# A change to a kernel

A Trainium2 kernel in raw Bass. Each change is traced through the code before it is run; then its result is given, and at the end why.

## The inputs

From the reference program:

~~~python
D_MODEL = 1024
BATCH = 1
SEQ = 512
DEPTH = 2
N_MIXERS = 2
N_GLA = (DEPTH + 1) // 2
N_POOL = DEPTH // 2
EPS = 1e-6
D_FF = 2816
GLA_HEADS = 4
GLA_KD = D_MODEL // 2
GLA_VD = D_MODEL
GLA_DK = GLA_KD // GLA_HEADS
GLA_DV = GLA_VD // GLA_HEADS
GATE_RANK = 16
GATE_TAU = 16.0
CHUNK = 64
POOL_WINDOWS = (2, 4, 8, 16)
POOL_GROUPS = len(POOL_WINDOWS)
POOL_GC = D_MODEL // POOL_GROUPS
MEM_LEN = 256
X_HEADS = 4
X_DH = D_MODEL // X_HEADS
kernel_name = "hybrid_gla_pool_macaron_memxattn"
_drawn_inputs = setup_inputs
def setup_inputs(seed: int = 0) -> dict:
    key = jax.random.key(seed)
    ks = iter(jax.random.split(key, 40))
    def nrm(shape, fan_in):
        return jax.random.normal(next(ks), shape, jnp.float32) * (fan_in ** -0.5)
    def gain(shape):
        return 1.0 + 0.02 * jax.random.normal(next(ks), shape, jnp.float32)
    def small(shape):
        return 0.01 * jax.random.normal(next(ks), shape, jnp.float32)
    D = D_MODEL
    return {
        "x": jax.random.normal(next(ks), (BATCH, SEQ, D), jnp.float32),
        "mem": jax.random.normal(next(ks), (BATCH, MEM_LEN, D), jnp.float32),
        "n_ffn1": gain((DEPTH, D)),
        "ffn1_w_gu": nrm((DEPTH, D, 2 * D_FF), D),
        "ffn1_w_down": nrm((DEPTH, D_FF, D), D_FF),
        "n_mix": gain((DEPTH, D)),
        "gla_w_in": nrm((N_GLA, D, 2 * GLA_KD + 2 * GLA_VD), D),
        "gla_w_g1": nrm((N_GLA, D, GATE_RANK), D),
        "gla_w_g2": nrm((N_GLA, GATE_RANK, GLA_KD), GATE_RANK),
        "gla_b_g": small((N_GLA, GLA_KD)),
        "gla_onorm": gain((N_GLA, GLA_DV)),
        "gla_w_out": nrm((N_GLA, GLA_VD, D), GLA_VD),
        "pool_w": nrm((N_POOL, POOL_GROUPS, POOL_GC, POOL_GC), POOL_GC),
        "pool_b": small((N_POOL, POOL_GROUPS, POOL_GC)),
        "pool_scale": gain((N_POOL, D)),
        "n_xattn": gain((DEPTH, D)),
        "n_mem": gain((DEPTH, D)),
        "x_w_q": nrm((DEPTH, D, D), D),
        "x_w_kv": nrm((DEPTH, D, 2 * D), D),
        "x_w_o": nrm((DEPTH, D, D), D),
        "n_ffn2": gain((DEPTH, D)),
        "ffn2_w_gu": nrm((DEPTH, D, 2 * D_FF), D),
        "ffn2_w_down": nrm((DEPTH, D_FF, D), D_FF),
        "n_final": gain((D,)),
    }
def setup_inputs(seed=0):
    import zlib
    import numpy as np
    out = dict(_drawn_inputs(seed))
    spreads = {}
    factors = {'n_ffn1': 4.032,
     'gla_b_g': 8.0,
     'gla_onorm': 5.109,
     'pool_b': 8.0,
     'pool_scale': 19.359,
     'n_xattn': 8.0,
     'n_mem': 8.0,
     'n_ffn2': 6.351,
     'n_final': 8.442}
    for name, (base, spread) in spreads.items():
        noise = np.random.default_rng([zlib.crc32(name.encode()), seed]).standard_normal(out[name].shape)
        drawn = base * np.exp(spread * noise) if base else spread * noise
        out[name] = __import__('jax').numpy.asarray(drawn.astype(out[name].dtype))
    for name, factor in factors.items():
        out[name] = (out[name] * factor).astype(out[name].dtype)
    return out
~~~

## The kernel

This version passes the check below. Parts that the changes do not touch are left out, as marked.

~~~python
from collections import namedtuple
from contextlib import ExitStack
import concourse.bass as bass
from concourse import mybir
F32 = mybir.dt.float32
F32R = mybir.dt.float32r
I32 = mybir.dt.int32
ALU = mybir.AluOpType
ACT = mybir.ActivationFunctionType
AX_X = mybir.AxisListType.X
P = 128
KB = 1024
def trunk(nc, io, out):
    _, SEQ, D = io.x.shape
    MEM = io.mem.shape[1]
    D_FF = io.ffn1_w_down.shape[1]
    T = SEQ // P
# ... lines 18 to 26 left out
    MT = MEM // P
# ... lines 28 to 33 left out
    at, slot_end, slot_rows = {}, [], []
# ... lines 35 to 37 left out
        at[name] = Place(len(slot_end), placed["parts"], placed["outs"])
# ... lines 39 to 46 left out
        for pair in range(C // 2):
            for g, (_, rows) in enumerate(GROUPS):
                place(("down", n, pair, g), 2, 2 if g == len(GROUPS) - 1 else 0, rows)
    def place_cross_keys(i):
        for pair in range(4):
# ... lines 52 to 59 stand in the diff
    def place_cross(i):
        for kind, *which in CROSS_ORDER[i]:
            if kind == "xv":
                place_value(i, *which)
            else:
                place((kind, i, *which), 2, 2, 0 if kind == "pv" else C)
        for pair in range(4):
# ... lines 67 to 80 left out
        for pair in range(4):
# ... lines 82 to 87 left out
        for pair in range(2):
# ... lines 89 to 101 left out
    LAST = 8
    H_BASE = {0: 0, 1: 8, 2: 16, 3: 24, 4: 32, 6: 40, 7: 48}
    ctx = ExitStack()
    with ctx:
# ... lines 106 to 110 left out
        with ExitStack() as early:
            early.enter_context(nc.sbuf_tensor("below_mem_tok", [P, C // 2, SEQ], F32))
            mem_tok = early.enter_context(nc.sbuf_tensor("mem_tok", [P, MT, D], F32))
            early.enter_context(nc.sbuf_tensor("below_mem_blocks", [P, C // 2, SEQ], F32))
            mem_blocks = early.enter_context(nc.sbuf_tensor("mem_blocks", [P, MT, D], F32))
        h_hi, h_lo = sb("h_hi", [P, C, SEQ], F32R), sb("h_lo", [P, C, SEQ], F32R)
# ... lines 117 to 122 stand in the diff
        rms_tok = sb("rms_tok", [P, T])
        acc = sb("acc", [P, SEQ])
# ... lines 125 to 153 left out
        def region(name, offset, shape, dt=F32):
            with ExitStack() as e:
                if offset:
                    e.enter_context(nc.sbuf_tensor(f"below_{name}", [P, offset // 4], F32))
                return e.enter_context(nc.sbuf_tensor(name, shape, dt))
# ... lines 159 to 181 left out
        qk_hi, qk_lo = region("qk_hi", 68 * KB, [P, 2, SEQ], F32R), region("qk_lo", 72 * KB, [P, 2, SEQ], F32R)
        qin_hi, qin_lo = region("qin_hi", 80 * KB, [P, SEQ], F32R), region("qin_lo", 82 * KB, [P, SEQ], F32R)
# ... lines 184 to 189 stand in the diff
        pT_hi, pT_lo = region("pT_hi", 16 * KB, [P, MT, SEQ], F32R), region("pT_lo", 20 * KB, [P, MT, SEQ], F32R)
        xv_hi, xv_lo = region("xv_hi", 40 * KB, [P, MT, D], F32R), region("xv_lo", 48 * KB, [P, MT, D], F32R)
        m_hi, m_lo = region("m_hi", 28 * KB, [P, C, MEM], F32R), region("m_lo", 72 * KB, [P, C, MEM], F32R)
        mem_norm = ((m_hi, m_lo), tuple(h[:, C // 2:, :].rearrange("p a (b n) -> p (a b) n", n=MEM) for h in (h_hi, h_lo)))
        pT_odd_hi = region("pT_odd_hi", 24 * KB, [P, MT, SEQ], F32R)
        pT_odd_lo = region("pT_odd_lo", 36 * KB, [P, MT, SEQ], F32R)
# ... lines 196 to 203 stand in the diff
        sums = region("sums", 8 * KB + 512, [P, 2, 2, PAD + SEQ])
        means = (sums[:, 0], sums[:, 1])
# ... lines 206 to 215 left out
        names = """first_loaded first_cols_done vec_loaded gates_loaded identity_ready consts_ready mask_ready
# ... lines 217 to 223 left out
                kst_hi_ready kst_lo_ready at_zeroed at_ready at_hi_ready at_lo_ready kv_done s_ready s_hi_ready
# ... lines 225 to 227 left out
                sum_inverted p_ready p_transposed pT_hi_ready pT_lo_ready xo_hi_ready
                pads_zeroed counts_ready shift_ready up_ready window_ready mean_ready
                p_hi_ready p_lo_ready
# ... lines 231 to 237 stand in the diff
        first_w_loaded = [sem(f"first_w_loaded{r}") for r in range(5)]
        block = ctx.enter_context(nc.Block())
# ... lines 240 to 242 left out
        def x_final(f, m):
            if f in X_OUT:
                return sig.evacuated, at[X_OUT[f]].out + m + 1
            return sig.x_ready, C * X_COUNTED.index(f) + m + 1
# ... lines 247 to 253 stand in the diff
        HALF = SEQ // 2
        OUT_BANK = (4, 6, *FREE_BANK, *LAST_BANK, 5, 4)
# ... lines 256 to 361 left out
        def _(pool):
# ... lines 363 to 395 left out
            def add_squares(f):
                for m in range(C - 2 if f == LAST else C):
                    pool.wait_ge(sig.sq_ready, C * (f - 1) + m + 1)
                    if m == 0:
# ... lines 400 to 403 left out
                        nc.gpsimd.tensor_copy(acc[:], sq[:, 0, :]).then_inc(sig.sq_added, 1)
                    else:
                        pool.wait_ge(sig.sq_added, C * (f - 1) + m)
# ... lines 407 to 422 stand in the diff
                pool.dma_start(vec_rows[row:row + vec.shape[0], :], vec).then_inc(sig.vec_loaded, 16)
                row += vec.shape[0]
            pool.dma_start(g1[:], io.gla_w_g1[0].rearrange("(k p) r -> p k r", p=P)).then_inc(sig.gates_loaded, 16)
            for part in range(6):
                pool.dma_start(g2[part * RANK:(part + 1) * RANK, :], io.gla_w_g2[0]).then_inc(sig.gates_loaded, 16)
            pool.wait_ge(sig.part_done, at[("down", 0, 0, 0)].part)
# ... lines 429 to 438 stand in the diff
            pool.dma_start(mem_cols[0][:], mem_scratch.rearrange("(c p) t -> p c t", p=P)).then_inc(sig.mem_loaded, 16)
            add_squares(2)
# ... lines 441 to 443 left out
            pool.wait_ge(sig.part_done, at[("gu", 1, 0)].part)
# ... lines 445 to 454 left out
        def _(pe):
# ... lines 456 to 462 left out
            def project(name, right, nrows=C, k0=0, feed=None, n=SEQ, middle=None, new=None, within=None):
                w = at[name].slot
                pe.wait_ge(sig.w_lo_ready, w + 1)
                if feed is not None:
                    banks = [chunk_bank(at[name].out + c) for c in range(2)]
                    for kk in range(nrows):
                        pe.wait_ge(sig.h_ready, H_BASE[feed] + kk + 1)
                        for c in range(2):
                            last = three_products(ps[:, banks[c], :], weights(w % 2, kk, c),
                                                  (right[0][:, kk, :], right[1][:, kk, :]), kk == 0, kk == nrows - 1)
                            if kk == nrows - 1:
                                last.then_inc(sig.part_done, 1)
                    norm(feed)
                    return
                for c in range(2):
# ... lines 478 to 486 left out
                    last.then_inc(sig.part_done, 1)
                    if middle is not None and c == 0:
                        middle()
            def project_wide(name, outs, half, left, tiles):
# ... lines 491 to 493 left out
                for tt in range(tiles):
# ... lines 495 to 501 left out
                    last.then_inc(sig.part_done, 1)
            def project_values(i, pair, half):
                project_wide(("xv", i, pair, half), ("xv", i, pair, 1), half, mem_norm[i], MT)
            def gate_logits(kk):
                if kk != 3:
                    return
# ... lines 508 to 514 stand in the diff
                        .then_inc(sig.z_done, 1)
            def norm(f):
# ... lines 517 to 519 left out
                if f in SUM_FEEDS:
                    pe.wait_ge(sig.acc_lo_ready, SUM_FEEDS.index(f) + 1)
# ... lines 522 to 528 left out
            def last_norm(half):
                pe.wait_ge(sig.sq_added, C * LAST - 1)
                pe.wait_ge(sig.half_sq, half + 1)
                for n in range(2):
                    ts = slice((2 * half + n) * P, (2 * half + n + 1) * P)
                    to = ps[:, (5, 7)[half], n:n + 1]
# ... lines 535 to 537 left out
            def last_chunk():
                k0, nrows = GROUPS[-1]
                w = at[("down", 3, C // 2 - 1, 2)].slot
                for half in range(2):
                    hs = slice(half * HALF, (half + 1) * HALF)
                    bank = (LAST_BANK[1], 7)[half]
                    if half == 0:
                        pe.wait_ge(sig.half_taken, 1)
# ... lines 546 to 716 left out
            def gla_transpose(h):
# ... lines 718 to 720 left out
                for c in range(2):
# ... lines 722 to 725 left out
                    last.then_inc(sig.part_done, 1)
# ... lines 727 to 729 left out
            def scores(i, h):
                n = HEADS * i + h
                pe.wait_ge(sig.evacuated, at[("xq", i, h)].out + 2)
                if h >= 2:
                    pe.wait_ge(sig.exp_done, T * (n - 1))
                else:
                    pe.wait_ge(sig.tok_ready, TOK_FEEDS.index(4 * i + 2) + 1)
# ... lines 737 to 744 left out
            def transpose_p(i, h):
                n = HEADS * i + h
                pe.wait_ge(sig.p_ready, n + 1)
                for mt in range(MT):
                    for tt in range(T):
                        last = nc.tensor.transpose(ps[:, 4 + 2 * (h % 2) + mt, tt * P:(tt + 1) * P],
                                                   p_tok[:, h, tt, mt * P:(mt + 1) * P], ident[:])
                last.then_inc(sig.p_transposed, 1)
# ... lines 753 to 759 stand in the diff
                    vs = slice(h * DH + c * P, h * DH + (c + 1) * P)
                    for mt in range(MT):
                        last = three_products(ps[:, bank, :], (xv_hi[:, mt, vs], xv_lo[:, mt, vs]),
                                              (right[0][:, mt, :], right[1][:, mt, :]), mt == 0, mt == MT - 1)
                    last.then_inc(sig.part_done, 1)
            def cross(i):
                hh = (h_hi, h_lo)
                project(("xq", i, 0), hh, feed=4 * i + 2)
                project(("xq", i, 1), hh, middle=lambda: scores(i, 0))
                project(("xq", i, 2), hh, middle=lambda: scores(i, 1))
                if i == 0:
                    project(("xq", 0, 3), hh, middle=lambda: scores(0, 2))
                    project_values(0, 0, 0)
# ... lines 773 to 780 stand in the diff
                else:
                    project(("xq", 1, 3), hh, middle=lambda: scores(1, 2))
# ... lines 783 to 791 left out
            def first_cross_out():
# ... lines 793 to 795 left out
                def accumulate(c, kks):
                    for kk in kks:
                        if kk % 2 == 0:
                            pe.wait_ge(sig.evacuated, at[("pv", 1, kk // 2)].out + 2)
# ... lines 800 to 807 left out
                for c in range(2):
                    accumulate(c, (6, 7)).then_inc(sig.part_done, 1)
# ... lines 810 to 830 left out
            def window_means(m):
# ... lines 832 to 836 left out
                for tt in range(T):
                    hi, lo = xt_hi[:, g, tt, ms], xt_lo[:, g, tt, ms]
                    n = min(BAND, SEQ - tt * P)
                    to = ps[:, bank, tt * P:tt * P + n]
# ... lines 841 to 950 left out
        def _(act):
            def hi_part(out_ap, in_ap, **kw):
                return nc.scalar.activation(out_ap, in_ap, ACT.Copy, **kw)
# ... lines 954 to 958 left out
            def split_next(w):
                if w + 2 < SLOTS:
                    split_hi(w % 2, 16 * ((w + 2) // 2 + 1), slot_end[w], slot_rows[w + 2])
# ... lines 962 to 1050 left out
            def part(name, c):
# ... lines 1052 to 1061 left out
            def decayed_qk(h):
# ... lines 1063 to 1072 left out
                hi_part(qk_hi[:], e[:]).then_inc(sig.qk_hi_ready, 1)
                act.wait_ge(sig.cross_scaled, 2 * h + 2)
                hi_part(cross_hi[:], cross_qk[:]).then_inc(sig.cross_hi_ready, 1)
                act.wait_ge(sig.last_diff, h + 1)
                nc.scalar.activation(e[:, 0, :], e[:, 0, :], ACT.Exp, scale=1.0 / TAU).then_inc(sig.last_exp, 1)
            def scores_split(h):
                act.wait_ge(sig.a_done, h + 1)
                hi_part(kst_hi[:], ps[:, 4, :].rearrange("p (t d) -> p t d", t=T)).then_inc(sig.kst_hi_ready, 1)
                act.wait_ge(sig.at_ready, h + 1)
                hi_part(am_hi[:], acc[:].rearrange("p (t d) -> p t d", t=T)).then_inc(sig.at_hi_ready, 1)
            def entering_q(h):
# ... lines 1084 to 1089 left out
                hi_part(qin_hi[:], e[:, 1, :]).then_inc(sig.qin_hi_ready, 1)
            def states(h):
                for n in range(T - 1):
# ... lines 1093 to 1108 stand in the diff
                    nc.scalar.activation(sq[:].rearrange("p a (b n) -> p (a b) n", n=DV)[:, tt, :],
                                         ps[:, bank, (tt % 2) * DV:(tt % 2 + 1) * DV], ACT.Square,
# ... lines 1111 to 1114 left out
            def value_split(h):
                act.wait_ge(*transposed_taken(h))
                hi_part(o_hi[:, 2 * (h % 2):2 * (h % 2) + 2, :], u[:]).then_inc(sig.o_hi_ready, 1)
            def memory_scale():
# ... lines 1119 to 1123 left out
                act.wait_ge(sig.mem_squared, MT)
                nc.scalar.activation(mem_rms[:], mem_rms[:], ACT.Sqrt, bias=eps[:]).then_inc(sig.mem_root, 1)
                act.wait_ge(sig.mem_rms_ready, 1)
                for mt in range(MT):
                    nc.scalar.activation(mem_tok[:, mt, :], mem_tok[:, mt, :], ACT.Copy,
                                         scale=mem_rms[:, mt:mt + 1]).then_inc(sig.mem_scaled, 1)
            def memory_store():
                columns_of = mem_scratch.rearrange("(b i) t -> i b t", i=32)
                for mt in range(MT):
                    act.wait_ge(sig.blocks_ready, mt + 1)
# ... lines 1134 to 1147 left out
            def cross_keys(i, pairs):
                for pair in pairs:
                    for c in range(2):
                        bank = part(("xk", i, pair), c)
                        hi_part(xk_hi[:, 2 * pair + c, :], ps[:, bank, 0:MEM]).then_inc(sig.xk_hi_ready, 1)
                    split_next(at[("xk", i, pair)].slot)
            def pool_output(m):
                o = at["pool"].out + m
                act.wait_ge(sig.evacuated, o)
                act.wait_ge(sig.part_done, at["pool"].part + m + 1)
                if m >= 2:
                    act.wait_ge(sig.x_ready, C * X_COUNTED.index(6) + m - 1)
                nc.scalar.activation(t[:, m % 2, :], ps[:, o % 4, :], ACT.Identity, bias=pool_shift[:, m:m + 1],
                                     scale=col("pool_scale", m)).then_inc(sig.evacuated, 1)
            def band_split():
                act.wait_ge(sig.band_step, 15)
                hi_part(later_hi[:], band[:, :, 1, :]).then_inc(sig.band_hi_ready, 1)
                hi_part(first_hi[:, :, 0:BAND], band[:, :, 0, :]).then_inc(sig.band_hi_ready, 1)
                hi_part(first_hi[:, :, BAND:], band[:, :, 0, BAND - 1:BAND].broadcast_to([P, 2, SEQ - BAND]))\
                    .then_inc(sig.band_hi_ready, 1)
            def tokens(tt):
                act.wait_ge(sig.xt_transposed, tt + 1)
                act.wait_ge(sig.tok_ready, TOK_FEEDS.index(5) + 1)
                hi_part(xt_hi[:, :, tt, :], ps[:, TOKENS_BANK[tt], :].rearrange("p (g c) -> p g c", g=2),
                        scale=rms_tok[:, tt:tt + 1]).then_inc(sig.xt_hi_ready, 1)
            def window_means(m):
                act.wait_ge(sig.band_done, m // 2 * 2 - 2)
                hi_part(pt_hi[:, m - 4, :], ps[:, BAND_BANK[m - 4], :], scale=gain(5, m)).then_inc(sig.pt_hi_ready, 1)
            def pooled(g):
                act.wait_ge(sig.mean_ready, g + 1)
                hi_part(p_hi[:, 2 * g:2 * g + 2, :], means[g][:, :, PAD:PAD + SEQ]).then_inc(sig.p_hi_ready, 1)
            def softmax(i, h):
                n = HEADS * i + h
                act.wait_ge(sig.neg_max_ready, n + 1)
                for tt in range(T):
                    nc.scalar.activation(p_tok[:, h, tt, :],
# ... lines 1184 to 1198 stand in the diff
            def cross_outputs(i, h):
                for c in range(2):
                    bank = part(("pv", i, h), c)
                    hi_part(xo_hi[:, 2 * h + c, :], ps[:, bank, :]).then_inc(sig.xo_hi_ready, 1)
# ... lines 1203 to 1210 left out
            def cross_query(i, h):
                for c in range(2):
# ... lines 1213 to 1217 left out
                    hi_part(xq_hi[:, 2 * (h % 2) + c, :], ps[:, bank, :]).then_inc(sig.xq_hi_ready, 1)
                if (i, h) != (1, 3):
                    split_next(at[("xq", i, h)].slot)
            def cross(i):
# ... lines 1222 to 1225 left out
                if i == 0:
                    cross_query(0, 3)
                    p_split(0, 0)
# ... lines 1229 to 1248 stand in the diff
                    cross_outputs(1, 0)
                    p_split(1, 2)
                    softmax(1, 3)
                    cross_outputs(1, 1)
                    cross_outputs(1, 2)
                    p_split(1, 3)
                    split_next(at[("xq", 1, 3)].slot)
# ... lines 1256 to 1260 left out
            def gates_split():
                act.wait_ge(sig.gates_loaded, 112)
                hi_part(g1_hi, g1[:].unsqueeze(2).broadcast_to([P, C, 3, RANK])).then_inc(sig.g_hi_ready, 1)
                hi_part(g2_all[:], g2[:]).then_inc(sig.g_hi_ready, 1)
# ... lines 1265 to 1267 left out
            def copy_in(m):
                act.wait_ge(sig.h_ready, m + 1)
                hi_part(x[:, m, :], ps[:, IN_BANK[m], :]).then_inc(sig.x_in_act, 1)
            act.wait_ge(sig.cols_ready, 1)
            for m in range(C):
                if m in FIRST:
# ... lines 1274 to 1276 left out
                    hi_part(w_hi[:, 0, rows_now, :], raw[:, 0, rows_now, :])\
                        .then_inc(sig.first_w_hi if r < PIECES - 1 else sig.w_hi_ready, 1)
                act.wait_ge(sig.part_done, at[("in", m)].part + 1)
                hi_part(h_hi[:, m, :], ps[:, IN_BANK[m], :], scale=gain(0, m)).then_inc(sig.h_hi_ready, 1)
# ... lines 1281 to 1404 left out
        def _(dve):
            def lo_part(out_ap, value, hi):
                return nc.vector.tensor_tensor(out_ap, value, hi.bitcast(F32), ALU.subtract)
# ... lines 1408 to 1413 left out
            def split_next(w):
                if w + 2 < SLOTS:
                    split_lo(w % 2, w + 3, slot_rows[w + 2])
            def part(name, c):
# ... lines 1418 to 1528 left out
            def last_squares():
                dve.wait_ge(sig.sq_ready, C * LAST - 1)
                dve.wait_ge(sig.sq_added, C * LAST - 2)
                nc.vector.tensor_tensor(acc[:], acc[:], sq[:, 0, :], ALU.add).then_inc(sig.sq_added, 1)
            def take_half():
                dve.wait_ge(sig.half_done, 2)
                dve.wait_ge(sig.half_x, 2)
                half_residual(7, slice(0, HALF), slice(HALF, SEQ), sig.half_taken)
                dve.wait_ge(sig.half_taken, 2)
            def last_scaled(half):
                hs = slice(half * HALF, (half + 1) * HALF)
                dve.wait_ge(sig.half_sq, half + 1)
                nc.vector.tensor_scalar_mul(x[:, C - 1, hs], x[:, C - 1, hs], gain(LAST, C - 1)).then_inc(sig.y_ready, 1)
            def last_inverse(half):
                dve.wait_ge(sig.tok_root, len(TOK_FEEDS) + half)
                nc.vector.reciprocal(rms_tok[:, 2 * half:2 * half + 2], rms_tok[:, 2 * half:2 * half + 2])\
                  .then_inc(sig.tok_ready, 1)
                dve.wait_ge(sig.tok_ready, len(TOK_FEEDS) + half)
            def plain_residual(name, f, m):
                bank = part(name, m % 2)
                nc.vector.tensor_tensor(x[:, m, :], ps[:, bank, :], x[:, m, :], ALU.add).then_inc(sig.evacuated, 1)
                if f is not None:
                    feed(f, m)
            def gates_negative(pair):
                hs = slice(2 * pair, 2 * pair + 2)
                dve.wait_ge(sig.z_biased, 2 * pair + 2)
                nc.vector.scalar_tensor_tensor((u, gate[1])[pair][:], b[:, hs, :], -1.0, b[:, hs, :],
                                               ALU.mult, ALU.min)\
                  .then_inc(sig.gate_neg, 1)
            def gates_sum(pair):
                hs, ln = slice(2 * pair, 2 * pair + 2), (u, gate[1])[pair]
                dve.wait_ge(sig.gate_ln, pair + 1)
                nc.vector.scalar_tensor_tensor(ln[:], b[:, hs, :], 0.0, ln[:], ALU.min, ALU.subtract)\
                  .then_inc(sig.gate_log, 1)
# ... lines 1563 to 1569 stand in the diff
                return ap.rearrange("p (n c) -> p n c", c=chunk)
            def decayed_qk(h, meanwhile=None):
# ... lines 1572 to 1584 left out
                nc.vector.tensor_tensor(e[:, 0, :], q[:, h % 2, :], e[:, 0, :], ALU.mult).then_inc(sig.qk_scaled, 1)
                nc.vector.tensor_tensor(e[:, 1, :], k[:, h % 2, :], e[:, 1, :], ALU.mult).then_inc(sig.qk_scaled, 1)
                dve.wait_ge(sig.cross_exp, 2 * h + 2)
                for half, factor in ((0, k), (1, q)):
                    nc.vector.tensor_tensor(halves(cross_qk[:])[:, :, half, :], halves(factor[:, h % 2, :])[:, :, half, :],
                                            halves(cross_qk[:])[:, :, half, :], ALU.mult).then_inc(sig.cross_scaled, 1)
                dve.wait_ge(sig.qk_hi_ready, h + 1)
                dve.wait_ge(sig.qk_scaled, 2 * h + 2)
                lo_part(qk_lo[:], e[:], qk_hi[:]).then_inc(sig.qk_lo_ready, 1)
# ... lines 1594 to 1598 left out
                lo_part(cross_lo[:], cross_qk[:], cross_hi[:]).then_inc(sig.cross_lo_ready, 1)
                dve.wait_ge(sig.last_exp, h + 1)
                nc.vector.tensor_tensor(k[:, h % 2, :], k[:, h % 2, :], e[:, 0, :], ALU.mult).then_inc(sig.kst_ready, 1)
            def scores_split(h):
                dve.wait_ge(sig.kst_hi_ready, h + 1)
                lo_part(kst_lo[:], ps[:, 4, :].rearrange("p (t d) -> p t d", t=T), kst_hi[:])\
# ... lines 1605 to 1611 stand in the diff
                    dve.wait_ge(sig.at_lo_ready, h)
                nc.vector.copy_predicated(masked, mask[:].bitcast(I32).unsqueeze(1).broadcast_to([P, T, P]),
                                          ps[:, 5, :].rearrange("p (t d) -> p t d", t=T)).then_inc(sig.at_ready, 1)
                dve.wait_ge(sig.at_hi_ready, h + 1)
                lo_part(am_lo[:], masked, am_hi[:]).then_inc(sig.at_lo_ready, 1)
            def entering_q(h):
                dve.wait_ge(sig.in_exp, h + 1)
                nc.vector.tensor_tensor(e[:, 1, :], q[:, h % 2, :], e[:, 1, :], ALU.mult).then_inc(sig.qin_ready, 1)
                dve.wait_ge(sig.qin_hi_ready, h + 1)
                lo_part(qin_lo[:], e[:, 1, :], qin_hi[:]).then_inc(sig.qin_lo_ready, 1)
            def states(h):
                dve.wait_ge(sig.decay_ready, h + 1)
                for n in range(T - 1):
# ... lines 1625 to 1630 left out
                    else:
                        dve.wait_ge(sig.s_ready, 3 * h + n)
                        nc.vector.scalar_tensor_tensor(S[:, n % 2, :], S[:, (n - 1) % 2, :], decay[:, n:n + 1], update,
                                                       ALU.mult, ALU.add).then_inc(sig.s_ready, 1)
                    dve.wait_ge(sig.s_hi_ready, 3 * h + n + 1)
# ... lines 1636 to 1641 stand in the diff
                    scaled_lo_part(v_lo[:, :, tt, :], ps[:, bank, :].rearrange("p (h d) -> p h d", h=2),
                                   rms_tok[:, tt:tt + 1], v_hi[:, :, tt, :]).then_inc(sig.evacuated, 1)
# ... lines 1644 to 1664 left out
            def gated(h):
                dve.wait_ge(sig.part_done, at[f"t{h}"].part + 2)
                for c in range(2):
                    bank = 6 + c if h == 1 else part(f"t{h}", c)
                    dve.wait_ge(sig.r_silu, 2 * h + c + 1)
                    nc.vector.scalar_tensor_tensor(u[:, c, :], ps[:, bank, :], col("gla_onorm", c),
                                                   gate[h % 2][:, c, :],
                                                   ALU.mult, ALU.mult).then_inc(transposed_taken(h)[0], 1)
# ... lines 1673 to 1699 left out
            def evacuate_split(name, c, n, hi_sem, hi_count, lo, hi):
                bank = part(name, c)
                dve.wait_ge(hi_sem, hi_count)
                lo_part(lo, ps[:, bank, 0:n], hi).then_inc(sig.evacuated, 1)
# ... lines 1704 to 1726 left out
                last.then_inc(sig.p_ready, 1)
            def turn_blocks(i, h):
# ... lines 1729 to 1744 stand in the diff
                               xv_lo[:, mt, vs], xv_hi[:, mt, vs])
            def cross_outputs(i, h):
                for c in range(2):
                    evacuate_split(("pv", i, h), c, SEQ, sig.xo_hi_ready, C * i + 2 * h + c + 1, xo_lo[:, 2 * h + c, :],
                                   xo_hi[:, 2 * h + c, :])
# ... lines 1750 to 1772 left out
            def cross(i):
# ... lines 1774 to 1777 left out
                if i == 0:
                    cross_query(0, 3)
                    p_split(0, 0)
                    p_split(0, 1)
# ... lines 1782 to 1797 stand in the diff
                else:
                    p_split(1, 0)
                    cross_query(1, 3)
                    p_split(1, 1)
                    cross_outputs(1, 0)
# ... lines 1803 to 1814 left out
            def windows(g):
# ... lines 1816 to 1823 left out
                for n, step in enumerate(steps):
# ... lines 1825 to 1827 left out
                    nc.vector.tensor_tensor(dst[:, :, PAD:], src[:, :, PAD:], src[:, :, PAD - step:PAD + SEQ - step],
                                            ALU.add).then_inc(sig.window_ready, 1)
# ... lines 1830 to 1880 left out
            for m in range(C):
                if m in FIRST:
# ... lines 1883 to 1888 left out
                    lo_part(w_lo[:, 0, rows_now, :], raw[:, 0, rows_now, :], w_hi[:, 0, rows_now, :])\
                        .then_inc(sig.first_w_lo if r < PIECES - 1 else sig.w_lo_ready, 1)
                dve.wait_ge(sig.h_hi_ready, m + 1)
                scaled_lo_part(h_lo[:, m, :], ps[:, IN_BANK[m], :], gain(0, m), h_hi[:, m, :]).then_inc(sig.h_ready, 1)
                if m % 2 == 1 and m < C - 1:
                    nc.vector.tensor_copy(x[:, m - 1, :], ps[:, IN_BANK[m - 1], :]).then_inc(sig.x_in_dve, 1)
            dve.wait_ge(sig.first_w_hi, PIECES)
            lo_part(w_lo[:, 1, 0:C // 2, :], raw[:, 1, 0:C // 2, :], w_hi[:, 1, 0:C // 2, :])\
                .then_inc(sig.first_w_lo, 1)
            dve.wait_ge(sig.w_hi_ready, 2)
            lo_part(w_lo[:, 1, C // 2:, :], raw[:, 1, C // 2:, :], w_hi[:, 1, C // 2:, :]).then_inc(sig.w_lo_ready, 1)
            nc.vector.tensor_copy(x[:, C - 2, :], ps[:, IN_BANK[C - 2], :]).then_inc(sig.x_in_dve, 1)
            dve.wait_ge(sig.x_in_act, 4)
            dve.wait_ge(sig.x_in_dve, 4)
# ... lines 1903 to 1906 left out
            nc.vector.tensor_tensor(gt[:], ps[0:3 * GR, 6, :], rms[0:3 * GR, :], ALU.mult).then_inc(sig.gt_ready, 1)
            dve.wait_ge(sig.gt_ready, 1)
            dve.wait_ge(sig.gt_hi_ready, 1)
            lo_part(gt_all[GR:2 * GR, :], gt[GR:2 * GR, :], gt_all[GR:2 * GR, :]).then_inc(sig.gt_lo_ready, 1)
# ... lines 1911 to 1917 left out
            query_key("K0", k, 1.0, between=gates_biased, split=False)
            split_next(at["K0"].slot)
# ... lines 1920 to 1929 stand in the diff
            decayed_qk(1, lambda: output_gate(0, split=False))
            split_next(at["R0"].slot)
# ... lines 1932 to 2069 left out
~~~

## The check

Each version is built for the chip and then run in the instruction-level simulator with its race detector on. The run must end, and the outputs must be finite and agree with the reference within bounds. A version can fail by a data race, a semaphore race, a deadlock, NaN or inf, wrong values, a read of memory that it has not written, or a refusal by the build. The simulator fills memory that was never written with NaN and refuses most reads of bytes that still belong to an earlier tile.

## Change 1, to the kernel above

~~~diff
--- before.py
+++ after.py
@@ -52,8 +52,8 @@
             place(("xk", i, pair), 2, 2, C)
             if (i, pair) == (0, 1):
                 place("t3", 2, 2)
-    CROSS_ORDER = ((("xq", 0), ("xq", 1), ("xq", 2), ("xq", 3), ("xv", 0, 0), ("xv", 0, 1), ("xv", 1, 0), ("pv", 0),
-                    ("xv", 1, 1), ("pv", 1), ("pv", 2), ("pv", 3)),
+    CROSS_ORDER = ((("xq", 0), ("xq", 1), ("xq", 2), ("xq", 3), ("xv", 0, 0), ("xv", 0, 1), ("xv", 1, 0), ("xv", 1, 1),
+                    ("pv", 0), ("pv", 1), ("pv", 2), ("pv", 3)),
                    (("xq", 0), ("xq", 1), ("xq", 2), ("xq", 3), ("pv", 0), ("pv", 1), ("pv", 2), ("pv", 3)))
     def place_value(i, pair, half):
         place(("xv", i, pair, half), MT, MT * half, C)
@@ -117,6 +117,7 @@
         mem_scratch = nc.dram_tensor("mem_scratch", [D, MEM], F32).ap()
         BY_BLOCKS = ((0, 0), (0, 1), (0, 2), (0, 3), (1, 0), (1, 1))
         p_scratch = nc.dram_tensor("p_scratch", [len(BY_BLOCKS), T, MEM, P], F32).ap()
+        rms_scratch = nc.dram_tensor("rms_scratch", [T, P], F32).ap()
         raw = sb("raw", [P, 2, C, COLS])
         w_hi, w_lo = sb("w_hi", [P, 2, C, COLS], F32R), sb("w_lo", [P, 2, C, COLS], F32R)
         rms = sb("rms", [P, SEQ])
@@ -184,6 +185,7 @@
         kst_hi, kst_lo = region("kst_hi", 76 * KB, [P, T, DK], F32R), region("kst_lo", 78 * KB, [P, T, DK], F32R)
         am_hi, am_lo = region("am_hi", 84 * KB, [P, T, P], F32R), region("am_lo", 86 * KB, [P, T, P], F32R)
         e = region("e", 88 * KB, [P, 2, SEQ])
+        scan_mask = region("scan_mask", 66 * KB, [P, SEQ])
         gate = (t, region("gate_odd", 92 * KB, [P, 2, SEQ]))
         mem_cols = (region("mem_cols0", 20 * KB, [P, C, MEM]), region("mem_cols1", 88 * KB, [P, C, MEM]))
         p_tok = region("p_tok", 0, [P, HEADS, T, MEM])
@@ -196,8 +198,19 @@
         xk_hi, xk_lo = region("xk_hi", 56 * KB, [P, C, MEM], F32R), region("xk_lo", 64 * KB, [P, C, MEM], F32R)
         xq_hi, xq_lo = region("xq_hi", 80 * KB, [P, 4, SEQ], F32R), region("xq_lo", 88 * KB, [P, 4, SEQ], F32R)
         xo_hi, xo_lo = region("xo_hi", 56 * KB, [P, C, SEQ], F32R), region("xo_lo", 80 * KB, [P, C, SEQ], F32R)
-        probs_T = ((pT_hi, pT_lo), (pT_odd_hi, pT_odd_lo))
+        probs_T = ((pT_hi, pT_lo), (pT_odd_hi, pT_odd_lo), (h_hi[:, 0:2, :], h_lo[:, 0:2, :]),
+                   (h_hi[:, 2:4, :], h_lo[:, 2:4, :]))
+        STORED_BY_ACT = ((0, 3), (1, 1))
+        def p_all_stored(n):
+            by_act = sum(which in STORED_BY_ACT for which in BY_BLOCKS[:n + 1])
+            if BY_BLOCKS[n] in STORED_BY_ACT:
+                return sig.p_stored_by_act, 64 * by_act
+            return sig.p_stored, 64 * (n + 1 - by_act)
+        def p_all_loaded(n):
+            return (sig.p_loaded_even, sig.p_loaded_odd)[n % 2], 32 * (n // 2 + 1)
         p_blocks = sq[:].rearrange("p a n -> p (a n)")
+        def p_columns(n):
+            return p_scratch[n].rearrange("t (b i) s -> i (t b) s", i=32)
         def p_raw(h):
             return p_tok[:, h, :, :].rearrange("p t m -> p (t m)").rearrange("p (a s) -> p a s", a=MT)
         up = region("up", 0, [P, 4, PAD + SEQ])
@@ -231,7 +244,7 @@
                 y_ready y_transposed y_out_by_dve y_out_by_act stored
                 tok_inverse tok_ready
                 band_step band_hi_ready band_lo_ready xt_transposed xt_hi_ready xt_lo_ready
-                band_done pt_hi_ready pt_lo_ready half_taken half_done half_x half_sq p_blocks_ready p_stored p_loaded first_w_hi first_w_lo x_in_act x_in_dve tok_squared t1_taken"""
+                band_done pt_hi_ready pt_lo_ready half_taken half_done half_x half_sq rms_stored tok_loaded p_stored_by_act p_blocks_ready p_stored p_loaded_even p_loaded_odd first_w_hi first_w_lo x_in_act x_in_dve tok_squared t1_taken"""
         sig = namedtuple("Semaphores", names)(*[sem(name) for name in names.split()])
         raw_loaded = [sem("raw_loaded_even"), sem("raw_loaded_odd")]
         x_loaded = [sem(f"x_loaded{r}") for r in range(6)]
@@ -247,7 +260,7 @@
         RMS_FEEDS = (0, 1, 3, 4, 5, 7)
         SUM_FEEDS = (1, 3, 4, 7)
         SPREAD_FEEDS = (0, 5)
-        TOK_FEEDS = (0, 1, 2, 5, 6, LAST)
+        TOK_FEEDS = (0, 2, 5, 6, LAST)
         OUT_PIECES = ((0, 0), (1, 0), (0, 1), (1, 1), (2, 0), (3, 0), (2, 1), (3, 1))
         LAST_BANK = tuple((at[("down", 3, C // 2 - 1, 2)].out + c) % 4 for c in range(2))
         FREE_BANK = tuple((bank + 2) % 4 for bank in LAST_BANK)
@@ -407,16 +420,16 @@
                         nc.gpsimd.tensor_tensor(acc[:], acc[:], sq[:, m % 2, :], ALU.add).then_inc(sig.sq_added, 1)
             def turn_p(i, h):
                 n = BY_BLOCKS.index((i, h))
-                pool.wait_ge(sig.p_blocks_ready, n + 1)
-                to = p_scratch[n].rearrange("t (b i) s -> i (t b) s", i=32)
-                for a in range(4):
-                    pool.dma_start(to[:, :, 32 * a:32 * (a + 1)],
-                                   p_blocks[32 * a:32 * (a + 1), :].rearrange("i (b j) -> i b j", j=32))\
-                        .then_inc(sig.p_stored, 16)
-                pool.wait_ge(sig.p_stored, 64 * (n + 1))
+                if (i, h) not in STORED_BY_ACT:
+                    pool.wait_ge(sig.p_blocks_ready, n + 1)
+                    for a in range(4):
+                        pool.dma_start(p_columns(n)[:, :, 32 * a:32 * (a + 1)],
+                                       p_blocks[32 * a:32 * (a + 1), :].rearrange("i (b j) -> i b j", j=32))\
+                            .then_inc(sig.p_stored, 16)
+                pool.wait_ge(*p_all_stored(n))
                 for mt in range(MT):
                     pool.dma_start(p_raw(h)[:, mt, :].rearrange("p (t s) -> p t s", t=T),
-                                   p_scratch[n].rearrange("t (a p) s -> a p t s", a=MT)[mt]).then_inc(sig.p_loaded, 16)
+                                   p_scratch[n].rearrange("t (a p) s -> a p t s", a=MT)[mt]).then_inc(p_all_loaded(n)[0], 16)
             row = 0
             pool.wait_ge(sig.h_ready, C)
             for vec in rows:
@@ -429,10 +442,16 @@
             pool.dma_start(mem_tok[:], io.mem[0].rearrange("(t p) d -> p t d", p=P)).then_inc(sig.mem_loaded, 16)
             add_squares(1)
             pool.wait_ge(sig.norm_summed, 1)
-            nc.gpsimd.memset(acc[:], 1.0).then_inc(sig.scanmask_ready, 1)
+            nc.gpsimd.memset(scan_mask[:], 1.0).then_inc(sig.scanmask_ready, 1)
             pool.wait_ge(sig.scanmask_ready, 1)
-            nc.gpsimd.memset(acc[:].rearrange("p (n c) -> p n c", c=P)[:, :, 0:1], 0.0)\
+            nc.gpsimd.memset(scan_mask[:].rearrange("p (n c) -> p n c", c=P)[:, :, 0:1], 0.0)\
               .then_inc(sig.scanmask_ready, 1)
+            nc.gpsimd.memset(acc[:], 0.0).then_inc(sig.at_zeroed, 1)
+            pool.wait_ge(sig.norm_ready, RMS_FEEDS.index(1) + 1)
+            pool.dma_start(rms_scratch.rearrange("t p -> (t p)").unsqueeze(0), rms[0:1, :]).then_inc(sig.rms_stored, 16)
+            pool.wait_ge(sig.rms_stored, 16)
+            pool.dma_start(rms_tok[:], rms_scratch.rearrange("t p -> p t"), allow_slow_non_contiguous=True)\
+                .then_inc(sig.tok_loaded, 16)
             pool.wait_ge(sig.mem_stored, MT * 4 * 16)
             pool.wait_ge(sig.qin_ready, HEADS)
             pool.wait_ge(sig.decay_ready, HEADS)
@@ -508,7 +527,6 @@
                 pe.wait_ge(sig.g_lo_ready, 2)
                 pe.wait_ge(sig.gt_lo_ready, 1)
                 pe.wait_ge(sig.norm_ready, 2)
-                pe.wait_ge(sig.tok_ready, TOK_FEEDS.index(1) + 1)
                 for h in range(HEADS):
                     hs = slice(h * DK, (h + 1) * DK)
                     nc.tensor.matmul(ps[:, 4 + h, :], g2_all[:, hs], gt_all[:], start=True, stop=True)\
@@ -753,7 +771,7 @@
             def weighted_values(i, h):
                 n = HEADS * i + h
                 pe.wait_ge(sig.pT_lo_ready, n + 1)
-                right = probs_T[h % 2]
+                right = probs_T[h]
                 pe.wait_ge(sig.evacuated, at[("xv", i, h // 2, 1)].out + MT)
                 for c in range(2):
                     bank = chunk_bank(at[("pv", i, h)].out + c)
@@ -773,8 +791,8 @@
                     scores(0, 3)
                     project_values(0, 0, 1)
                     project_values(0, 1, 0)
+                    project_values(0, 1, 1)
                     weighted_values(0, 0)
-                    project_values(0, 1, 1)
                     weighted_values(0, 1)
                     weighted_values(0, 2)
                     weighted_values(0, 3)
@@ -1093,16 +1111,20 @@
                     act.wait_ge(sig.s_ready, 3 * h + n + 1)
                     hi_part(S_hi[:, n, :], S[:, n % 2, :]).then_inc(sig.s_hi_ready, 1)
             def values(pair):
+                act.wait_ge(sig.tok_loaded, 16)
                 for tt in range(T):
                     bank = part(("V", pair, 1), tt)
                     hi_part(v_hi[:, :, tt, :], ps[:, bank, :].rearrange("p (h d) -> p h d", h=2),
                             scale=rms_tok[:, tt:tt + 1]).then_inc(sig.v_hi_ready, 1)
             def output_gate(h):
+                if h < 3:
+                    split_next(at[f"R{h}"].slot)
                 for c in range(2):
                     act.wait_ge(sig.evacuated, at[f"R{h}"].out + c + 1)
                     nc.scalar.activation(gate[h % 2][:, c, :], gate[h % 2][:, c, :], ACT.Silu)\
                       .then_inc(sig.r_silu, 1)
-                split_next(at[f"R{h}"].slot)
+                if h == 3:
+                    split_next(at["R3"].slot)
             def outputs(h):
                 for tt in range(T):
                     bank = part(f"c{h}", tt // 2)
@@ -1184,15 +1206,22 @@
                                          ps[:, 4 + 2 * (h % 2) + tt // 2, (tt % 2) * MEM:(tt % 2 + 1) * MEM],
                                          ACT.Exp, bias=sbias[:, tt:tt + 1], scale=rms_tok[:, tt:tt + 1],
                                          accum_out=ssum[:, tt:tt + 1]).then_inc(sig.exp_done, 1)
+            def store_p(i, h):
+                n = BY_BLOCKS.index((i, h))
+                act.wait_ge(sig.p_blocks_ready, n + 1)
+                for a in range(4):
+                    act.dma_start(p_columns(n)[:, :, 32 * a:32 * (a + 1)],
+                                  p_blocks[32 * a:32 * (a + 1), :].rearrange("i (b j) -> i b j", j=32))\
+                       .then_inc(sig.p_stored_by_act, 16)
             def p_split(i, h):
                 if (i, h) in BY_BLOCKS:
-                    act.wait_ge(sig.p_loaded, 32 * (BY_BLOCKS.index((i, h)) + 1))
+                    act.wait_ge(*p_all_loaded(BY_BLOCKS.index((i, h))))
                 else:
                     act.wait_ge(sig.p_transposed, h - 1)
                 if h >= 2:
-                    act.wait_ge(sig.part_done, at[("pv", i, h - 2)].part + 2)
+                    act.wait_ge(sig.part_done, at[("xq", i, 3)].part + 2)
                 raw_p = p_raw(h) if (i, h) in BY_BLOCKS else ps[:, 4 + 2 * (h % 2):6 + 2 * (h % 2), :]
-                hi_part(probs_T[h % 2][0][:], raw_p).then_inc(sig.pT_hi_ready, 1)
+                hi_part(probs_T[h][0][:], raw_p).then_inc(sig.pT_hi_ready, 1)
             def cross_values(i, pair, mt):
                 bank = part(("xv", i, pair, 1), mt)
                 hi_part(xv_hi[:, mt, pair * 2 * DH:(pair + 1) * 2 * DH], ps[:, bank, :]).then_inc(sig.xv_hi_ready, 1)
@@ -1229,20 +1258,22 @@
                     p_split(0, 1)
                     split_next(at[("xv", 0, 0, 0)].slot)
                     softmax(0, 3)
+                    split_next(at[("xv", 0, 0, 1)].slot)
                     cross_values(0, 0, 0)
                     cross_values(0, 0, 1)
-                    split_next(at[("xv", 0, 0, 1)].slot)
+                    store_p(0, 3)
                     split_next(at[("xv", 0, 1, 0)].slot)
-                    cross_outputs(0, 0)
                     p_split(0, 2)
                     cross_values(0, 1, 0)
                     cross_values(0, 1, 1)
+                    cross_outputs(0, 0)
+                    p_split(0, 3)
                     cross_outputs(0, 1)
-                    p_split(0, 3)
                     cross_outputs(0, 2)
                     split_next(at[("xv", 0, 1, 1)].slot)
                     cross_outputs(0, 3)
                 else:
+                    store_p(1, 1)
                     p_split(1, 0)
                     cross_query(1, 3)
                     p_split(1, 1)
@@ -1563,7 +1594,7 @@
                 dve.wait_ge(sig.gate_log, pair + 1)
                 dve.wait_ge(sig.scanmask_ready, 2)
                 for c in range(2):
-                    nc.vector.tensor_tensor_scan(b[:, 2 * pair + c, :], acc[:], ln[:, c, :], 0.0, ALU.mult, ALU.add)\
+                    nc.vector.tensor_tensor_scan(b[:, 2 * pair + c, :], scan_mask[:], ln[:, c, :], 0.0, ALU.mult, ALU.add)\
                       .then_inc(sig.b_ready, 1)
                 dve.wait_ge(sig.b_ready, 2 * pair + 2)
             def by_chunk(ap, chunk):
@@ -1605,7 +1636,6 @@
                     .then_inc(sig.kst_lo_ready, 1)
                 masked = acc[:].rearrange("p (t d) -> p t d", t=T)
                 if h == 0:
-                    nc.vector.memset(acc[:], 0.0).then_inc(sig.at_zeroed, 1)
                     dve.wait_ge(sig.at_zeroed, 1)
                     dve.wait_ge(sig.mask_ready, 1)
                 else:
@@ -1636,6 +1666,7 @@
                     dve.wait_ge(sig.s_ready, 3 * h + n + 1)
                     lo_part(S_lo[:, n, :], S[:, n % 2, :], S_hi[:, n, :]).then_inc(sig.s_lo_ready, 1)
             def values(pair, tiles):
+                dve.wait_ge(sig.tok_loaded, 16)
                 for tt in tiles:
                     bank = part(("V", pair, 1), tt)
                     dve.wait_ge(sig.v_hi_ready, T * pair + tt + 1)
@@ -1729,16 +1760,16 @@
                 n = BY_BLOCKS.index((i, h))
                 dve.wait_ge(sig.p_ready, HEADS * i + h + 1)
                 if n > 0:
-                    dve.wait_ge(sig.p_stored, 64 * n)
+                    dve.wait_ge(*p_all_stored(n - 1))
                 nc.vector.transpose(p_blocks, p_tok[:, h, :, :].rearrange("p t m -> p (t m)"))\
                     .then_inc(sig.p_blocks_ready, 1)
             def p_split(i, h):
                 n = HEADS * i + h
                 if (i, h) in BY_BLOCKS:
-                    dve.wait_ge(sig.p_loaded, 32 * (BY_BLOCKS.index((i, h)) + 1))
+                    dve.wait_ge(*p_all_loaded(BY_BLOCKS.index((i, h))))
                 dve.wait_ge(sig.pT_hi_ready, n + 1)
                 raw_p = p_raw(h) if (i, h) in BY_BLOCKS else ps[:, 4 + 2 * (h % 2):6 + 2 * (h % 2), :]
-                lo_part(probs_T[h % 2][1][:], raw_p, probs_T[h % 2][0][:]).then_inc(sig.pT_lo_ready, 1)
+                lo_part(probs_T[h][1][:], raw_p, probs_T[h][0][:]).then_inc(sig.pT_lo_ready, 1)
             def cross_values(i, pair, mt):
                 vs = slice(pair * 2 * DH, (pair + 1) * 2 * DH)
                 evacuate_split(("xv", i, pair, 1), mt, 2 * COLS, sig.xv_hi_ready, MT * (2 * i + pair) + mt + 1,
@@ -1782,16 +1813,16 @@
                     split_next(at[("xv", 0, 0, 0)].slot)
                     softmax(0, 3)
                     turn_blocks(0, 3)
+                    split_next(at[("xv", 0, 0, 1)].slot)
                     cross_values(0, 0, 0)
                     cross_values(0, 0, 1)
-                    split_next(at[("xv", 0, 0, 1)].slot)
                     split_next(at[("xv", 0, 1, 0)].slot)
-                    cross_outputs(0, 0)
                     p_split(0, 2)
                     cross_values(0, 1, 0)
                     cross_values(0, 1, 1)
+                    cross_outputs(0, 0)
+                    p_split(0, 3)
                     cross_outputs(0, 1)
-                    p_split(0, 3)
                     cross_outputs(0, 2)
                     split_next(at[("xv", 0, 1, 1)].slot)
                     cross_outputs(0, 3)
@@ -1920,10 +1951,9 @@
             gates_sum(0)
             decayed_qk(0)
             split_next(at["V", 0, 0].slot)
-            values(0, (0, 1))
+            values(0, range(T))
+            scores_split(0)
             gates_sum(1)
-            values(0, (2, 3))
-            scores_split(0)
             split_next(at["V", 0, 1].slot)
             entering_q(0)
             states(0)
~~~

### Trace

1. The diff, hunk by hunk.
- CROSS_ORDER: `("xv",1,1)` moves ahead of `("pv",0)` for i=0.
- New DRAM `rms_scratch` [4,128].
- New `scan_mask`, region 66 KB, 2 KB.
- `probs_T` grows to four pairs, two of them views of h_hi/h_lo. STORED_BY_ACT, p_all_stored, p_all_loaded and p_columns are added.
- Semaphores: rms_stored, tok_loaded, p_stored_by_act, and p_loaded split in two.
- TOK_FEEDS loses 1.
- Pool: turn_p skips two stores; scan mask goes to scan_mask; acc is zeroed; rms goes through DRAM to rms_tok.
- PE: a tok_ready wait goes; probs_T[h]; xv(0,1,1) runs earlier.
- ACT: values waits tok_loaded; output_gate splits first; store_p; p_split waits; order in cross.
- DVE: scan_mask read, memset removed, waits, order in cross and in head 0.

2. Placement against issue order. Let xv(0,0,1) have outs o, o+1. The halves 0 have `MT * half` = 0 outs, so xv(0,1,1) gets o+2, o+3 and pv(0,0) gets o+4, o+5. PE issues xv(0,1,0), xv(0,1,1), pv(0,0), pv(0,1) in that order. DVE increments `evacuated` through cross_values(0,0,*), cross_values(0,1,*), cross_outputs(0,0), the same order. ACT follows it too. The four weight slots keep their order, because pv has 0 rows.

3. Does the earlier xv(0,1,*) reuse a live bank? With four rotating banks, o+2 and o+3 replace o-2 and o-1, the outs of xq(0,3), drained by cross_query(0,3). pv(0,0) replaces o and o+1, drained by cross_values(0,0,*). The wait lines of project_wide are left out, but they go by `at[...]`, so they shift with the placement. weighted_values waits `evacuated` for xv(0,h//2,1).out + MT, and for h=2,3 that is now met before any pv is evacuated.

4. Can the new cross order lock? PE needs weights for xv(0,1,1), two slots after xv(0,0,1), made by `split_next(at[("xv", 0, 0, 1)].slot)`. ACT and DVE now do it before cross_values(0,0,*), and it needs only xv(0,0,1) finished on PE. pv(0,0) needs pT 1 and xv(0,0,1) evacuated. cross_outputs(0,0) on both engines comes before p_split(0,3); pv(0,0) does not need that split. No cycle appears.

5. probs_T for h=2,3: h_hi and h_lo chunks 0:2 and 2:4. Who still reads them? xq(i,0..3) read h_hi. The ACT line `act.wait_ge(sig.part_done, at[("xq", i, 3)].part + 2)` covers the last matmul of that projection, and DVE's lo write follows pT_hi_ready. `mem_norm[1]` is `h[:, C // 2:, :]`, chunks 4 to 7, disjoint. The early mem_tok and mem_blocks also sit 8 KB in, above chunk 3. The old wait on pv(h-2) protected shared pT buffers that are no longer shared within one i.

6. Next writer of those chunks: the following feed. It needs the complete cross output, whose last rows come from xo of h=3, hence from part_done of pv(i,3), after pv(i,2) in PE order. For i=1, first_cross_out waits kk 6 at `pv(1,3).out + 2` before its last sums. Matmuls complete in program order, by the Trainium skill's page on TensorE, so that count covers the earlier reads. Closed. The slices keep shape [P,2,SEQ] and F32R.

7. Store counts. BY_BLOCKS n=3 and n=5 are ACT's. p_all_stored: n=0,1,2 give p_stored 64, 128, 192; n=3 gives by_act 64; n=4 gives 64*(5-1)=256; n=5 gives 128. Pool issues stores for n=0,1,2,4: 64, 128, 192, 256. DVE before block n=4 waits by_act 64, before n=5 p_stored 256. Every reader of sq is drained before its next transpose.

8. Load counts. n=0..5 give even 32, odd 32, even 64, odd 64, even 96, odd 96; two DMAs of 16 each. Could even>=32 be met by load 2? Load 2 follows store 2 on Pool's queue, while loads 0 and 2 share a semaphore. The Trainium skill's DMA page warns that two in-flight DMAs on one semaphore can fill each other's count. Before the change, load 1 could meet the wait for load 0 on the same queue in the same way, and split parity only narrows that exposure. Load 3 (odd) is issued after turn_blocks(0,3), which follows DVE's p_split(0,1) wait on odd 32, so the newly early load through ACT is ordered. A residual doubt remains for n=0 and 2.

9. ACT stores. store_p(0,3) waits p_blocks_ready 4; DVE's turn_blocks(0,3) stands before its cross_values, and needs p_stored 192 only. Pool waits by_act before loading p_tok, so the load follows DVE's read of p_tok. store_p(1,1) waits for 6; DVE's calls before `p_split(1, 0)` are left out, so turn_blocks(1,1) cannot be placed from print. It must precede p_split(1,1); ACT's later work would be needed first by p_split(1,0) on DVE, so a lock requires turn_blocks(1,1) between those two, where the printed list has only cross_query(1,3). p_split(1,0), cross_query(1,3), p_split(1,1) stand consecutively with no turn, so it lies earlier. Closed.

10. rms_tok through DRAM. norm_ready 2 marks feed 1's rms, as the PE wait before z already uses. The store is [1,512] to [1,512]; Pool waits rms_stored 16, then loads p,t = rms[t*128+p]. Both readers wait tok_loaded 16. Feed 3's rewrite of rms comes after values on ACT and DVE, hence after the store. Feed 2's rewrite of rms_tok also follows values. Feed 0's use ends before norm_ready reaches 1, since 0 is a SPREAD feed.

11. TOK_FEEDS of length 5: index(LAST)=4, so four earlier increments and half 0 gives 5; `len(TOK_FEEDS) + half` is 5, then 6. index(2)+1=2 agrees with feeds 0 and 2. The removed PE wait named a feed that no longer has a token sum; norm_ready 2 remains. Whether some left-out line asks for index(1) is not visible; the printed ones are gone.

12. acc and scan_mask. Pool zeroes acc after norm_summed 1, so PE has used feed 1's splits. The mask no longer lives there, so scores_split(0) before gates_sum(1) is legal: scan reads scan_mask after scanmask_ready 2. DVE's copy_predicated waits at_zeroed 1. Who else holds 66 to 68 KB? Printed: xk_lo 64 to 72 KB, written by DVE after the scans; qk_hi starts at 68 KB. The GLA regions in lines 159 to 181 are left out, so no clash is shown.

13. DVE order in head 0. scores_split(0) needs ACT's kst_hi and at_hi; gates_sum(1) needs gate_ln 2. Neither printed ACT function needs b of pair 1 for head 0. ACT's own call list is left out.

14. output_gate on ACT: split_next(R_h) needs R_h's parts done, which need no Silu of head h. For h=3 the old order stays. w_hi counts stay in slot order.

15. Weighing. No printed line yields a certain failure. The riskiest new accesses are the probability splits into h_hi chunks 0:4, closed by the wait on xq(i,3).part + 2, and the shared parity semaphore of step 8. Open points are unseen occupants of 66 KB and the semaphore total. The forecast is a pass.

Verdict before the run: it passes the check (chance of passing: 77 in 100).

### Result

The version passed the check.

## Why change 1 passed

A near version failed with a semaphore race:

~~~text
SemaphoreRace: Pool (I-633) increments semaphore 233:p_loaded from 96 to 112 and is not ordered after Activation (I-7216)'s wait for it >= 96, which can be met by Pool (I-630) (incremented it to 80), Pool (I-631) (incremented it to 96) and also by Pool (I-631) (incremented it to 96) and this update: on hardware the wait may pass after either.
~~~

From that version to this one:

~~~diff
--- before.py
+++ after.py
@@ -207,4 +207,6 @@
                 return sig.p_stored_by_act, 64 * by_act
             return sig.p_stored, 64 * (n + 1 - by_act)
+        def p_all_loaded(n):
+            return (sig.p_loaded_even, sig.p_loaded_odd)[n % 2], 32 * (n // 2 + 1)
         p_blocks = sq[:].rearrange("p a n -> p (a n)")
         def p_columns(n):
@@ -243,5 +245,5 @@
                 tok_inverse tok_ready
                 band_step band_hi_ready band_lo_ready xt_transposed xt_hi_ready xt_lo_ready
-                band_done pt_hi_ready pt_lo_ready half_taken half_done half_x half_sq rms_stored tok_loaded p_stored_by_act p_blocks_ready p_stored p_loaded first_w_hi first_w_lo x_in_act x_in_dve tok_squared t1_taken"""
+                band_done pt_hi_ready pt_lo_ready half_taken half_done half_x half_sq rms_stored tok_loaded p_stored_by_act p_blocks_ready p_stored p_loaded_even p_loaded_odd first_w_hi first_w_lo x_in_act x_in_dve tok_squared t1_taken"""
         sig = namedtuple("Semaphores", names)(*[sem(name) for name in names.split()])
         raw_loaded = [sem("raw_loaded_even"), sem("raw_loaded_odd")]
@@ -428,5 +430,5 @@
                 for mt in range(MT):
                     pool.dma_start(p_raw(h)[:, mt, :].rearrange("p (t s) -> p t s", t=T),
-                                   p_scratch[n].rearrange("t (a p) s -> a p t s", a=MT)[mt]).then_inc(sig.p_loaded, 16)
+                                   p_scratch[n].rearrange("t (a p) s -> a p t s", a=MT)[mt]).then_inc(p_all_loaded(n)[0], 16)
             row = 0
             pool.wait_ge(sig.h_ready, C)
@@ -1214,5 +1216,5 @@
             def p_split(i, h):
                 if (i, h) in BY_BLOCKS:
-                    act.wait_ge(sig.p_loaded, 32 * (BY_BLOCKS.index((i, h)) + 1))
+                    act.wait_ge(*p_all_loaded(BY_BLOCKS.index((i, h))))
                 else:
                     act.wait_ge(sig.p_transposed, h - 1)
@@ -1765,5 +1767,5 @@
                 n = HEADS * i + h
                 if (i, h) in BY_BLOCKS:
-                    dve.wait_ge(sig.p_loaded, 32 * (BY_BLOCKS.index((i, h)) + 1))
+                    dve.wait_ge(*p_all_loaded(BY_BLOCKS.index((i, h))))
                 dve.wait_ge(sig.pT_hi_ready, n + 1)
                 raw_p = p_raw(h) if (i, h) in BY_BLOCKS else ps[:, 4 + 2 * (h % 2):6 + 2 * (h % 2), :]
~~~

The risk sat in the load counts. `turn_p` now issues no Pool store for `(0, 3)` and `(1, 1)`, so Pool passes from load 2 straight to load 3, held only by `p_stored_by_act`. `store_p(0, 3)` precedes ACT's `p_split(0, 2)`, so load 3 need not follow that wait.

With one `p_loaded`, that wait asked for 96. Load 2 brings 64 to 80 and 96 (I-630, I-631). I-633 brings 96 to 112, which by the counts of 32 a load is the first half of load 3. The message says I-631 and I-633 could meet the wait without I-630.

`p_all_loaded` with `.then_inc(p_all_loaded(n)[0], 16)` removes this. Load 2 counts even to 64, load 3 odd to 64, and loads 4 and 5 part the same way. Between loads of equal parity stands a Pool store waited for in full: stores 1 and 2 between loads 0 and 2, store 2 between 1 and 3, store 4 between 2 and 4 and between 3 and 5.

The rule behind the message: an increment that a wait did not count must be ordered after that wait or after the increments that the wait counted. That a later completed Pool store covers an earlier load is inferred from the checker's results. The DMA page supports it for the chip: SWDGE posts from all 16 engines, with strongly ordered increments.

The trace in hindsight. The forecast was right. Step 8 reached the deciding place but left it open. False there: "load 1 could meet the wait for load 0 on the same queue in the same way". In the old kernel Pool's four stores of block 1, waited to `p_stored` 128, lay between loads 0 and 1. Also false: "split parity only narrows that exposure". It separates the pairs 2/3 and 4/5, the only loads without a Pool store between them. The result settles the doubt for n=0 and 2, at least for the checker, along with the 66 KB region and the semaphore total. Steps 3, 9, 11, 12 and 13 leaned on left-out lines; step 10's end of feed 0's use was a guess. Step 12's list of printed occupants of 66 to 68 KB is also incomplete: `xo_hi`, 16 KB from 56 KB, covers that range too.

To carry over. When a store moves to another engine's queue, check whether its completion wait also kept successive loads apart on a shared semaphore; if so, adjacent loads need separate semaphores or another ordering.
